# A change to a kernel

A Trainium2 kernel in Tile for eight cores. Each change is traced through the code before it is run; then its result is given, and at the end why.

## The inputs

From the reference program:

~~~python
D_MODEL = 1024
BATCH = 1
SEQ = 512
DEPTH = 1
HEAD_DIM = 64
D_MIX = D_MODEL
D_MIX_A = D_MIX // 2
D_MIX_B = D_MIX - D_MIX_A
N_HEADS_A = D_MIX_A // HEAD_DIM
DIFF_QK_DIM = HEAD_DIM // 2
N_HEADS_B = D_MIX_B // HEAD_DIM
GQA_GROUP = 4
N_KV_B = N_HEADS_B // GQA_GROUP
D_FF = ((8 * D_MODEL // 3 + 127) // 128) * 128
GRID_W = 64
ROPE_THETA = 10000.0
ROPE_AXIS_DIM = HEAD_DIM // 2
N_BUCKETS = 32
MAX_DISTANCE = 128
Q_BLOCK = 128
EPS = 1e-6
COLS_QA = N_HEADS_A * 2 * DIFF_QK_DIM
COLS_KA = N_HEADS_A * 2 * DIFF_QK_DIM
COLS_VA = N_HEADS_A * HEAD_DIM
COLS_QB = N_HEADS_B * HEAD_DIM
COLS_KB = N_KV_B * HEAD_DIM
COLS_VB = N_KV_B * HEAD_DIM
D_IN_PROJ = COLS_QA + COLS_KA + COLS_VA + COLS_QB + COLS_KB + COLS_VB
kernel_name = "hybrid_diffattn_gqa_axialrope_macaron"
_first_inputs = setup_float32
_narrow_inputs = setup_float32
~~~

The reference program's inputs, by name, type and shape, before any split over the cores:

~~~text
x: bfloat16 [1, 512, 1024]
ffn1_norm: bfloat16 [1, 1024]
ffn1_w_gate: bfloat16 [1, 1024, 2816]
ffn1_w_up: bfloat16 [1, 1024, 2816]
ffn1_w_down: bfloat16 [1, 2816, 1024]
mix_norm: bfloat16 [1, 1024]
w_in: bfloat16 [1, 1024, 2304]
lambda_q1: bfloat16 [1, 32]
lambda_k1: bfloat16 [1, 32]
lambda_q2: bfloat16 [1, 32]
lambda_k2: bfloat16 [1, 32]
diff_subln: bfloat16 [1, 64]
q_norm: bfloat16 [1, 64]
k_norm: bfloat16 [1, 64]
rel_bias: bfloat16 [32, 8]
w_out: bfloat16 [1, 1024, 1024]
ffn2_norm: bfloat16 [1, 1024]
ffn2_w_gate: bfloat16 [1, 1024, 2816]
ffn2_w_up: bfloat16 [1, 1024, 2816]
ffn2_w_down: bfloat16 [1, 2816, 1024]
final_norm: bfloat16 [1024]
~~~

## The kernel

This version passes the check below.

~~~python
import math
from contextlib import ExitStack
import numpy as np
import ml_dtypes
import concourse.bass as bass
from concourse import mybir
F32 = mybir.dt.float32
BF = mybir.dt.bfloat16
HF = mybir.dt.float16
AF = mybir.ActivationFunctionType
OP = mybir.AluOpType
AX = mybir.AxisListType
EPS = 1e-6
def input_shard_spec():
    return {
        "x": (None, "core_a", None),
        "ffn1_w_gate": (None, None, ("core_b", "hbm")),
        "ffn1_w_up": (None, None, ("core_b", "hbm")),
        "ffn1_w_down": (None, ("core_b", "hbm"), None),
        "ffn2_w_gate": (None, None, ("core_b", "hbm")),
        "ffn2_w_up": (None, None, ("core_b", "hbm")),
        "ffn2_w_down": (None, ("core_b", "hbm"), None),
        "rel_bias": (None, ("core_a", "core_b", "hbm")),
    }
def _consts():
    bf, hf = ml_dtypes.bfloat16, np.float16
    c = {}
    ident = np.eye(128)
    blk = np.zeros((128, 128))
    blk[:64, :64] = 1
    blk[64:, 64:] = 1
    sel2 = np.zeros((128, 4, 128))
    for R in range(8):
        for q in range(16):
            for h in range(4):
                sel2[R * 16 + q, h, (R // 4) * 64 + q * 4 + h] = 1
    c["cb"] = np.concatenate([blk, ident[::-1]], axis=1).astype(bf)
    c["cs"] = sel2.reshape(128, 512).astype(bf)
    rot = np.zeros((128, 128))
    for i in range(0, 128, 2):
        rot[i + 1, i] = -1.0
        rot[i, i + 1] = 1.0
    pos = np.arange(512)
    inv = 10000.0 ** (-np.arange(0, 32, 2, dtype=np.float32) / 32)
    ang = np.concatenate([(pos // 64)[:, None] * inv, (pos % 64)[:, None] * inv], axis=1)
    ang = np.repeat(ang, 2, axis=1).T
    sel1 = np.zeros((128, 32))
    for R in range(8):
        for q in range(16):
            sel1[R * 16 + q, (R // 4) * 16 + q] = 1
    c["csel"] = sel1.astype(hf)
    c["cf"] = np.concatenate([rot, np.concatenate([np.cos(ang)] * 2), np.concatenate([np.sin(ang)] * 2)], axis=1).astype(hf)
    rel = 511 - np.arange(1024)
    n = np.abs(rel)
    nf = np.maximum(n, 1).astype(np.float32)
    large = 8 + (np.log(nf / np.float32(8)) / np.float32(math.log(16)) * np.float32(8)).astype(np.int32)
    large = np.minimum(large, 15)
    bk = np.where(rel > 0, 16, 0) + np.where(n < 8, n, large)
    c["coh"] = (bk.reshape(128, 8)[:, :, None] == np.arange(32)).astype(bf)
    c["cpair"] = np.kron(np.eye(32), np.ones((4, 4))).astype(np.float32)
    return c
def kernel(tc, ins, outs):
    with tc.manual_schedule():
        _body(tc, ins, outs)
ORDER = """
pB x1g0 lam qk x1g7 x1g5 kz0 kz1 x1g2 S20 x1g1 qr TP01 x1g3 S00 M20 x1g6 sqB prot t1 S10 M00 E20 S31 pV M10 E00 x1g4
t2 E10 M31 pssB S30 t3 rB S21 DA31 vT S01 TA20 M21 TA00 XA20 TP31 qkB XA00 TA31 M30 pvt E21 S11 kBT TP11 M01 vb SB1
E30 TA21 M11 DA01 SB0 TA10 XA31 MB1 DA11 TQ0 TA01 XA10 MB0 SB3 DB1 XA01 TA11 MB3 TA30 DB0 XA11 SB2 AA0 MB2 XA30 DB3
TQ1 TB0 O10 AA1 XA21 RR0 RA0 DB2 AA3 CA0 O11 TB1 EB0 OA0 AA2 RR1 RA1 QA0 TQ3 O13 CA1 EB1 OA1 TB3 RR3 RA3 AB0 QA1 O12 TQ2 CA3
EB3 RR2 RA2 TB2 OA3 AB1 rA1 CA2 RB0 AB3 QA3 Y1 RB1 EB2 OA2 nA1 Y0 QA2 OB0 RB3 OB1 AB2 nA0 OB3 OT1 rA3 RB2 OT0
OX1 nA3 OX0 nA2 OB2 OT3 OT2 OX3 OX2
"""
def _body(tc, ins, outs):
    nc = tc.nc
    out = outs[0]
    V, A, T, G, SP = nc.vector, nc.scalar, nc.tensor, nc.gpsimd, nc.sync
    cst = _consts()
    with ExitStack() as es:
        wp = es.enter_context(tc.sbuf_pool(name="wp", bufs=1))
        sb = es.enter_context(tc.sbuf_pool(name="sb", bufs=1))
        wk = es.enter_context(tc.sbuf_pool(name="wk", bufs=4))
        ps = es.enter_context(tc.psum_pool(name="ps", bufs=1))
        def bank(shape, dtype=F32, name="bank"):
            return ps.tile(shape, dtype, tag="bank", bufs=6, name=name)
        def aux(shape, dtype=F32, name="aux"):
            return ps.tile(shape, dtype, tag="aux", bufs=2, name=name)
        def sync_dep(inst, on):
            tc.add_manual_dep(inst.ins, on.ins.name,
                              mybir.DependencyInfo(mybir.DependencyClass.Sync, mybir.DependencyReason.DATA), reason="pace")
        def const(name, dt, eng, after=None):
            arr = cst[name]
            d = nc.inline_tensor(arr, name=name)
            tl = sb.tile(list(arr.shape), dt, name=name)
            i = eng.dma_start(out=tl[:], in_=d[:])
            if after is not None:
                sync_dep(i, after)
            return tl
        A.preload_act_table_set("natural_log_exp_and_others")
        wz = sb.tile([128, 512], BF, name="wz")
        V.memset(wz[:], 0.0)
        grow = sb.tile([24, 128], BF, name="grow")
        G.dma_start(out=grow[0:8, :], in_=ins["ffn1_norm"][0].rearrange("(c p) -> c p", p=128))
        ident = sb.tile([128, 128], BF, name="ident")
        G.memset(ident[:], 0.0)
        G.affine_select(out=ident[:], in_=ident[:], compare_op=OP.not_equal, fill=1.0, base=0,
                        pattern=[[-1, 128]], channel_multiplier=1)
        rb = sb.tile([128, 1, 32], BF, name="rb")
        G.dma_start(out=rb[:, 0, :], in_=bass.AP(ins["rel_bias"], 0, [[0, 128], [1, 32]]))
        G.dma_start(out=grow[8:16, :], in_=ins["mix_norm"][0].rearrange("(c p) -> c p", p=128))
        G.dma_start(out=grow[16:24, :], in_=ins["ffn2_norm"][0].rearrange("(c p) -> c p", p=128))
        xt = [sb.tile([128, 1024], BF, name=f"x{t}") for t in range(2)]
        def load_x(h):
            for t in range(2):
                SP.dma_start(out=xt[t][:, h * 512:(h + 1) * 512], in_=ins["x"][0, t * 128:(t + 1) * 128, h * 512:(h + 1) * 512])
        load_x(0)
        wgu1 = wp.tile([128, 8, 1408], BF, name="wgu1", tag="wgu")
        def load_gu(dst, wg, wu, groups, first=None):
            for lo, hi in groups:
                r = slice(lo * 128, hi * 128)
                q = [SP.dma_start(out=dst[:, lo:hi, 0:704], in_=wg[0, r, :].rearrange("(c p) f -> p c f", p=128)),
                     SP.dma_start(out=dst[:, lo:hi, 768:1408], in_=wu[0, r, 0:640].rearrange("(c p) f -> p c f", p=128))]
                if hi == 8:
                    q.append(SP.dma_start(out=dst[:, :, 704:768], in_=wu[0, :, 640:704].rearrange("(c p) f -> p c f", p=128)))
                if first is not None:
                    for i in q:
                        sync_dep(i, first)
        def load_d(dst, wd):
            for lo, hi in ((0, 2), (2, 5)):
                SP.dma_start(out=dst[:, lo:hi, :], in_=wd[0, lo * 128:hi * 128, :].rearrange("(b p) d -> p b d", p=128))
            SP.dma_start(out=dst[64:128, 5, :], in_=wd[0, 640:704, :])
        load_gu(wgu1, ins["ffn1_w_gate"], ins["ffn1_w_up"], ((0, 1),))
        load_x(1)
        load_gu(wgu1, ins["ffn1_w_gate"], ins["ffn1_w_up"], ((1, 2), (2, 3), (3, 4), (4, 5), (5, 6), (6, 8)))
        ones = sb.tile([128, 128], BF, name="ones")
        G.memset(ones[:], 1.0)
        wd1 = wp.tile([128, 6, 1024], BF, name="wd1")
        G.memset(wd1[0:64, 5, :], 0.0)
        load_d(wd1, ins["ffn1_w_down"])
        coh = const("coh", BF, SP)
        sel1 = const("csel", HF, SP)[:]
        pid = SP.partition_id()
        kvo = SP.snap((pid // 4) * 64)
        ho = SP.snap(pid * 64)
        wi = wp.tile([128, 8, 384], BF, name="wi")
        w_in = ins["w_in"][0]
        offs = [ho, 512 + ho, 1536 + ho, 2048 + kvo, 1024 + ho, 2176 + kvo]
        def load_wi(k):
            return SP.dma_start(out=wi[:, :, k * 64:(k + 1) * 64],
                                in_=w_in[:, bass.ds(offs[k], 64)].rearrange("(c p) f -> p c f", p=128))
        for k in range(5):
            load_wi(k)
        epst = sb.tile([128, 2], F32, name="epst")
        G.memset(epst[:, 0:1], EPS)
        G.memset(epst[:, 1:2], EPS / 16)
        onesh = sb.tile([128, 128], HF, name="onesh")
        G.memset(onesh[:], 1.0)
        e0 = sb.tile([128, 1], F32, name="e0")
        G.memset(e0[:], 1.0 / 128)
        gsf = sb.tile([128, 1], F32, name="gsf")
        G.memset(gsf[64:128], 1.0)
        wd2 = wp.tile([128, 6, 1024], BF, name="wd2")
        G.memset(wd2[0:64, 5, :], 0.0)
        hT = sb.tile([128, 6, 256], HF, name="hT")
        G.memset(hT[0:64, 5, :], 0.0)
        h2 = sb.tile([128, 6, 256], BF, name="h2")
        G.memset(h2[0:64, 5, :], 0.0)
        rc1 = [[sb.tile([128, 512], HF, name=f"rc1_{t}{d}") for d in range(2)] for t in range(2)]
        hall = [[sb.tile([128, 8, 128], HF, name=f"hall{t}{k}") for k in range(2)] for t in range(2)]
        rall = [sb.tile([128, 8, 32], HF, name=f"rall{t}") for t in range(2)]
        oall = sb.tile([128, 8, 64], BF, name="oall")
        xall = [sb.tile([128, 8, 32 * n], BF, name=f"xall{k}") for k, n in enumerate((2, 2, 4))]
        rall2 = sb.tile([128, 8, 32], F32, name="rall2")
        rc2 = [[sb.tile([128, 512], BF, name=f"rc2_{t}{d}") for d in range(2)] for t in range(2)]
        fall = [sb.tile([128, 8, 256], BF, name=f"fall{k}") for k in range(2)]
        flat = [rc1[t][d] for t in range(2) for d in range(2)] + hall[0] + hall[1] + rall + [oall] + xall + [rall2] + \
               [rc2[t][d] for t in range(2) for d in range(2)] + fall
        cc = es.enter_context(tc.collective(replica_groups=[list(range(8))], shared_outs=[x[:] for x in flat], sems=len(flat)))
        sem_of = {id(x): s for x, s in zip(flat, cc.sems)}
        def send(dst, src, **pat):
            s = sem_of[id(dst)]
            n = cc.remote_dma_broadcast_einops(dst[:], src, remote_sem=s, **pat)
            cc.wait_inc(s, n, acquire=[dst[:]])
        lamv = sb.tile([128, 4, 32], BF, name="lamv")
        for k, nm in enumerate(["lambda_q1", "lambda_k1", "lambda_q2", "lambda_k2"]):
            G.dma_start(out=lamv[:, k, :], in_=ins[nm][0:1, :].broadcast_to([128, 32]))
        gqk = sb.tile([128, 1], BF, name="gqk")
        G.dma_start(out=gqk[0:64], in_=ins["q_norm"][0].rearrange("(p o) -> p o", o=1))
        G.dma_start(out=gqk[64:128], in_=ins["k_norm"][0].rearrange("(p o) -> p o", o=1))
        gsl = sb.tile([128, 1], BF, name="gsl")
        G.dma_start(out=gsl[0:64], in_=ins["diff_subln"][0].rearrange("(p o) -> p o", o=1))
        gf = sb.tile([128, 256], BF, name="gf")
        cb = const("cb", BF, SP)
        blk, flip = cb[:, 0:128], cb[:, 128:256]
        kz = [sb.tile([128, 512], HF, name=f"kz{m}") for m in range(3)]
        for m in range(3):
            G.memset(kz[m][:], 0.0)
        x2z = sb.tile([128, 8, 2, 32, 4], BF, name="x2z")
        G.memset(x2z[:], 0.0)
        vb = sb.tile([128, 4, 2, 65], BF, name="vb")
        G.memset(vb[:], 1.0)
        gqf = sb.tile([128, 1], F32, name="gqf")
        rotg = sb.tile([128, 128], HF, name="rotg")
        cosg = sb.tile([128, 512], HF, name="cosg")
        def lnexp(outt, ss, scale, eps=0):
            A.activation(out=outt, in_=ss, func=AF.Ln, bias=epst[0:ss.shape[0], eps:eps + 1], scale=scale)
            A.activation(out=outt, in_=outt, func=AF.Exp, scale=-0.5)
        def warm(n, name):
            pw = bank([128, 512], name=name)
            for _ in range(n):
                T.matmul(pw[:], lhsT=wz[:, 0:128], rhs=wz[:], start=True, stop=True, skip_group_check=True)
        warm(5, "pw0")
        ss0 = sb.tile([128, 3], F32, name="ss0")
        junk = sb.tile([128, 1024], BF, name="junk", tag="junk0")
        junkv = sb.tile([128, 1024], BF, name="junkv", tag="junk1")
        xnT = sb.tile([128, 8, 256], HF, name="xnT")
        gT = sb.tile([128, 3, 8], F32, name="gT")
        g1f = sb.tile([128, 8], F32, name="g1f")
        pg = aux([128, 8], BF, name="pg")
        pT0a, pT1 = [bank([128, 4, 256], BF, name=f"pT{k}") for k in range(2)]
        pT0b = aux([128, 4, 256], BF, name="pT0b")
        def transpose_x(pT, cs):
            for t in range(2):
                for c in cs:
                    T.transpose(pT[:, c % 4, t * 128:(t + 1) * 128], xt[t][:, c * 128:(c + 1) * 128], ident[:])
        A.activation(out=junk[:, 0:512], in_=xt[0][:, 0:512], func=AF.Square, accum_out=ss0[:, 0:1])
        T.transpose(pg[:], grow[0:8, :], ident[0:8, 0:8])
        V.tensor_scalar(out=g1f[:], in0=pg[:], scalar1=1.0 / 16, scalar2=None, op0=OP.mult)
        for pT, cs in ((pT0a, (0, 1)), (pT0b, (2, 3))):
            transpose_x(pT, cs)
            for c in cs:
                V.tensor_scalar(out=xnT[:, c, :], in0=pT[:, c, :], scalar1=g1f[:, c:c + 1], scalar2=None, op0=OP.mult)
        r0 = sb.tile([128, 2], F32, name="r0")
        r16 = sb.tile([128, 2], F32, name="r16")
        dg = sb.tile([128, 2, 128], HF, name="dg")
        r128 = sb.tile([128, 2], F32, name="r128")
        def second_half():
            transpose_x(pT1, range(4, 8))
            for c in range(4, 8):
                A.activation(out=xnT[:, c, :], in_=pT1[:, c % 4, :], func=AF.Copy, scale=g1f[:, c:c + 1])
            A.activation(out=junk[:, 512:1024], in_=xt[0][:, 512:1024], func=AF.Square, accum_out=ss0[:, 2:3])
            V.tensor_tensor_reduce(out=junkv[:], in0=xt[1][:], in1=xt[1][:], scale=1.0, scalar=0.0,
                                   op0=OP.mult, op1=OP.add, accum_out=ss0[:, 1:2])
            V.tensor_tensor(out=ss0[:, 0:1], in0=ss0[:, 0:1], in1=ss0[:, 2:3], op=OP.add)
            lnexp(r0[:], ss0[:, 0:2], 1.0 / 1024)
            A.preload_act_table_set("silu_and_others")
            V.tensor_scalar(out=r16[:], in0=r0[:], scalar1=16.0, scalar2=None, op0=OP.mult)
            for t in range(2):
                V.tensor_scalar(out=dg[:, t, :], in0=ident[:], scalar1=r16[:, t:t + 1], scalar2=None, op0=OP.mult)
            V.tensor_scalar(out=r128[:], in0=r0[:], scalar1=128.0, scalar2=None, op0=OP.mult)
        def gu(acc, w, rhs, b, c):
            o = acc[b][:] if b < 5 else acc[b][:]
            if b < 5:
                T.matmul(o[:, 0:256], lhsT=w[:, c, b * 128:(b + 1) * 128], rhs=rhs(c),
                         start=(c == 0), stop=(c == 7), skip_group_check=True)
                return T.matmul(o[:, 256:512], lhsT=w[:, c, 768 + b * 128:896 + b * 128], rhs=rhs(c),
                         start=False, stop=(c == 7), skip_group_check=True)
            else:
                T.matmul(o[:, 0:256], lhsT=w[:, c, 640:768], rhs=rhs(c),
                         start=(c == 0), stop=(c == 7), skip_group_check=True)
        def finish(acc, b, rbt, ht, hs):
            lo = 0 if b < 5 else 64
            n = 128 if b < 5 else 64
            tg = wk.tile([128, 256], F32, name="tg", tag="e0")
            V.tensor_tensor(out=tg[lo:128], in0=acc[b][0:n, 0:256], in1=rbt[0:n, :], op=OP.mult)
            s = wk.tile([128, 256], F32, name="sg", tag="e1")
            A.activation(out=s[lo:128], in_=tg[lo:128], func=AF.Silu)
            def second():
                u = acc[b][:, 256:512] if b < 5 else acc[b][64:128, 0:256]
                V.scalar_tensor_tensor(out=ht[lo:128, b, :], in0=s[lo:128], scalar=hs, in1=u, op0=OP.mult, op1=OP.mult)
            return second
        def swiglu(w, rhs, rbt, ht, hs, KO, mids, post=None):
            acc = [bank([128, 512], name=f"acc{b}") for b in range(6)]
            for c in range(KO):
                for b in range(5):
                    i = gu(acc, w, rhs, b, c)
                if c in mids:
                    mids[c]()
            if post is not None:
                post(i)
            prev = None
            for b in range(6):
                for c in range(KO if b < 5 else 0, 8):
                    gu(acc, w, rhs, b, c)
                nxt = finish(acc, b, rbt, ht, hs)
                if prev is not None:
                    prev()
                prev = nxt
            prev()
        rb1 = sb.tile([128, 256], F32, name="rb1")
        gmx = sb.tile([128, 8, 1], F32, name="gmx")
        bvec = sb.tile([128, 8], BF, name="bvec")
        bdram = nc.dram_tensor("bias_vec", [1024], BF)
        bw = sb.tile([128, 896], BF, name="bw")
        def mid1():
            pg = aux([128, 24], BF, name="pg")
            T.transpose(pg[:], grow[:], ident[0:24, 0:24])
            V.tensor_copy(out=gT[:].rearrange("p k c -> p (k c)"), in_=pg[:])
            V.tensor_scalar(out=gmx[:, :, 0], in0=gT[:, 1, :], scalar1=1.0 / 16, scalar2=None, op0=OP.mult)
            prb = aux([128, 256], name="prb")
            for t in range(2):
                T.matmul(prb[:, t * 128:(t + 1) * 128], lhsT=onesh[:], rhs=dg[:, t, :], start=True, stop=True, skip_group_check=True)
            V.tensor_copy(out=rb1[:], in_=prb[:])
        def bias_out():
            A.dma_start(out=bdram[:].rearrange("(p j) -> p j", j=8), in_=bvec[:])
            A.dma_start(out=bw[:], in_=bass.AP(bdram, 0, [[1, 128], [1, 896]]))
        def bias_vec():
            bsel = sb.tile([128, 8, 32], F32, name="bsel")
            G.tensor_tensor(out=bsel[:], in0=coh[:], in1=rb[:].broadcast_to([128, 8, 32]), op=OP.mult)
            bsum = sb.tile([128, 8], F32, name="bsum")
            V.tensor_reduce(out=bsum[:], in_=bsel[:], axis=AX.X, op=OP.add)
            V.tensor_copy(out=bvec[:], in_=bsum[:])
        swiglu(wgu1, lambda c: xnT[:, c, :], rb1, hT, 0.25, 6, {0: second_half, 4: mid1})
        G.tensor_scalar(out=gqf[0:64], in0=gqk[0:64], scalar1=0.125, scalar2=None, op0=OP.mult)
        G.tensor_scalar(out=gqf[64:128], in0=gqk[64:128], scalar1=1.0, scalar2=None, op0=OP.mult)
        G.tensor_scalar(out=gsf[0:64], in0=gsl[0:64], scalar1=0.8, scalar2=None, op0=OP.mult)
        A.preload_act_table_set("natural_log_exp_and_others")
        part1 = [[sb.tile([128, 512], HF, name=f"part1_{t}{d}", tag=f"part{t}{d}") for d in range(2)] for t in range(2)]
        x1p = [bank([128, 8, 2, 16], name=f"x1p{t}") for t in range(2)]
        x1v = [x1p[t][:].rearrange("p c a q -> p c (a q)") for t in range(2)]
        hnT = sb.tile([128, 2, 8, 32], HF, name="hnT")
        sq1 = sb.tile([128, 2, 8, 32], BF, name="sq1")
        x1s = sb.tile([128, 8, 64], F32, name="x1s")
        r1 = sb.tile([128, 2, 32], HF, name="r1")
        r1f = sb.tile([128, 2, 32], F32, name="r1f")
        rnat = sb.tile([128, 512], HF, name="rnat")
        bt = sb.tile([128, 896], F32, name="bt")
        gate = []
        def down1(t, d, bs, pd):
            for b in bs:
                i = T.matmul(pd[:], lhsT=hT[:, b, t * 128:(t + 1) * 128], rhs=wd1[:, b, d * 512:(d + 1) * 512],
                             start=(b == 0), stop=(b == 5))
            return i
        def share1(t, d, pd):
            V.scalar_tensor_tensor(out=part1[t][d][:], in0=pd[:], scalar=r128[:, t:t + 1],
                                   in1=xt[t][:, d * 512:(d + 1) * 512], op0=OP.mult, op1=OP.add)
            send(rc1[t][d], part1[t][d][:], rearrange="R (S q) f -> S (R q) f")
        def send_h(t, k):
            send(hall[t][k], hnT[:, t, 4 * k:4 * k + 4].rearrange("p c f -> p (c f)"), repeat="R p f -> S p R f")
        def gather_x1(t):
            for c in range(8):
                T.matmul(x1p[t][:, c, :, :], lhsT=rc1[t][c // 4][:, (c % 4) * 128:(c % 4 + 1) * 128], rhs=sel1, start=True, stop=True, skip_group_check=True)
            for k in range(2):
                ck = slice(4 * k, 4 * k + 4)
                V.tensor_tensor(out=hnT[:, t, ck], in0=x1v[t][:, ck], in1=gmx[:, ck].broadcast_to([128, 4, 32]), op=OP.mult)
                if k == 0 or t == 1:
                    send_h(t, k)
            A.activation(out=sq1[:, t], in_=x1v[t], func=AF.Square, scale=1.0 / 16)
        def norm_x1(t):
            pss = aux([128, 32], name="pss1")
            for c in range(8):
                gate.append(T.matmul(pss[:], lhsT=ones, rhs=sq1[:, t, c, :], start=(c == 0), stop=(c == 7)))
            A.activation(out=r1f[:, t], in_=pss[:], func=AF.Ln, bias=epst[:, 1:2], scale=1.0 / 1024)
            A.activation(out=r1[:, t], in_=r1f[:, t], func=AF.Exp, scale=-0.5)
            send(rall[t], r1[:, t], repeat="R p f -> S p R f")
            for a in range(2):
                A.activation(out=x1s[:, :, (2 * a + t) * 16:(2 * a + t + 1) * 16], in_=x1v[t][:, :, a * 16:(a + 1) * 16], func=AF.Copy, scale=0.25)
        def nat_r(t):
            for a in range(2):
                V.tensor_copy(out=rnat[:, (2 * a + t) * 128:(2 * a + t + 1) * 128].rearrange("p (r i) -> p r i", r=8),
                              in_=rall[t][:].rearrange("p r (a i) -> p a r i", a=2)[:, a])
        def proj(p, k, t, cs=range(8)):
            po = p[:].rearrange("p (a t r i) -> p t a r i", a=2, t=2, r=8)[:, t]
            for c in cs:
                T.matmul(po, lhsT=wi[:, c, k * 128:(k + 1) * 128],
                         rhs=hall[t][c // 4][:].rearrange("p r (c a i) -> p c a r i", a=2, i=16)[:, c % 4],
                         start=(c == 0), stop=(c == 7), skip_group_check=True)
        pd = bank([128, 512], name="pd1")
        down1(0, 0, range(5), pd)
        pdn = bank([128, 512], name="pd1")
        down1(0, 1, range(2), pdn)
        bias_vec()
        bias_out()
        down1(0, 0, range(5, 6), pd)
        share1(0, 0, pd)
        down1(0, 1, range(2, 6), pdn)
        share1(0, 1, pdn)
        pd = bank([128, 512], name="pd1")
        down1(1, 0, range(1), pd)
        sync_dep(load_wi(5), down1(1, 0, range(1, 4), pd))
        down1(1, 0, range(4, 6), pd)
        share1(1, 0, pd)
        for h in range(2):
            hs = slice(512 + h * 256, 768 + h * 256)
            pd = bank([128, 256], name="pd1h")
            for b in range(6):
                T.matmul(pd[:], lhsT=hT[:, b, 128:256], rhs=wd1[:, b, hs], start=(b == 0), stop=(b == 5))
            V.scalar_tensor_tensor(out=part1[1][1][:, h * 256:(h + 1) * 256], in0=pd[:], scalar=r128[:, 1:2],
                                   in1=xt[1][:, hs], op0=OP.mult, op1=OP.add)
            if h == 0:
                gather_x1(0)
        send(rc1[1][1], part1[1][1][:], rearrange="R (S q) f -> S (R q) f")
        send_h(0, 1)
        norm_x1(0)
        pbt = []
        for lo, hi in ((0, 4), (4, 7)):
            pb = aux([128, 512], name="pbt")
            for j in range(lo, hi):
                T.matmul(pb[:, (j - lo) * 128:(j - lo + 1) * 128], lhsT=bw[:, 768 - 128 * j:896 - 128 * j], rhs=flip,
                         start=True, stop=True, skip_group_check=True)
            pbt.append(pb)
        A.activation(out=bt[:, 0:512], in_=pbt[0][:], func=AF.Copy)
        cf = const("cf", HF, SP, gate[-1])
        rot, cos, sin = cf[:, 0:128], cf[:, 128:640], cf[:, 640:1152]
        pA = bank([128, 512], name="pA")
        pV = bank([128, 512], name="pV")
        pB = bank([128, 512], name="pB")
        lo, hi = range(4), range(4, 8)
        proj(pA, 0, 0, lo)
        gather_x1(1)
        A.activation(out=bt[:, 512:896], in_=pbt[1][:, 0:384], func=AF.Copy)
        proj(pB, 1, 0, lo)
        proj(pV, 2, 0, lo)
        norm_x1(1)
        G.tensor_scalar(out=rotg[:], in0=rot, scalar1=gqf[:], scalar2=None, op0=OP.mult)
        G.tensor_scalar(out=cosg[:], in0=cos, scalar1=gqf[:], scalar2=None, op0=OP.mult)
        proj(pA, 0, 0, hi)
        nat_r(0)
        lsum = sb.tile([128, 2], F32, name="lsum")
        ljunk = sb.tile([128, 32], F32, name="ljunk")
        for k in range(2):
            V.tensor_tensor_reduce(out=ljunk[:], in0=lamv[:, 2 * k, :], in1=lamv[:, 2 * k + 1, :], scale=1.0, scalar=0.0,
                                   op0=OP.mult, op1=OP.add, accum_out=lsum[:, k:k + 1])
        lexp = sb.tile([128, 2], F32, name="lexp")
        A.activation(out=lexp[:], in_=lsum[:], func=AF.Exp)
        nat_r(1)
        proj(pA, 0, 1)
        wo = wp.tile([128, 8, 1024], BF, name="wo")
        for lo in (0, 64):
            i = SP.dma_start(out=wo[lo:lo + 64], in_=ins["w_out"][0, lo * 8:lo * 8 + 512, :].rearrange("(r p) d -> p r d", p=64))
            sync_dep(i, gate[-1])
        wgu2 = wp.tile([128, 8, 1408], BF, name="wgu2", tag="wgu")
        load_gu(wgu2, ins["ffn2_w_gate"], ins["ffn2_w_up"], ((0, 2), (2, 4), (4, 6), (6, 8)), gate[-1])
        sync_dep(SP.dma_start(out=wd2[:, 0:2, :], in_=ins["ffn2_w_down"][0, 0:256, :].rearrange("(b p) d -> p b d", p=128)), gate[-1])
        sync_dep(SP.dma_start(out=wd2[:, 2:4, :], in_=ins["ffn2_w_down"][0, 256:512, :].rearrange("(b p) d -> p b d", p=128)), gate[-1])
        nlam = sb.tile([128, 1], F32, name="nlam")
        x1g = sb.tile([128, 8, 64], F32, name="x1g")
        qk = sb.tile([128, 512], HF, name="qk")
        qr = sb.tile([128, 512], HF, name="qr")
        sqB = sb.tile([128, 512], BF, name="sqB")
        vT = sb.tile([128, 512], BF, name="vT")
        rB = sb.tile([128, 512], HF, name="rB")
        rBf = sb.tile([128, 512], F32, name="rBf", tag="junk0")
        t1 = sb.tile([128, 512], HF, name="t1")
        t2 = sb.tile([128, 512], HF, name="t2")
        t3 = sb.tile([128, 512], HF, name="t3")
        qkB = sb.tile([128, 512], HF, name="qkB")
        rz = sb.tile([128, 4, 3], F32, name="rz")
        c2 = sb.tile([128, 4], F32, name="c2")
        nm = sb.tile([128, 4, 3], F32, name="nm")
        oA = sb.tile([128, 4, 64], F32, name="oA")
        o1 = sb.tile([128, 4, 65], F32, name="o1")
        ez = sb.tile([128, 4], F32, name="ez")
        junkm = sb.tile([128, 512], BF, name="junkm", tag="junk1")
        osb = sb.tile([128, 4, 128], BF, name="osb")
        osend = sb.tile([128, 8, 4, 16], BF, name="osend")
        sqA = sb.tile([128, 64], BF, name="sqA")
        ssA = sb.tile([128, 4], F32, name="ssA")
        rA = sb.tile([128, 4], F32, name="rA")
        st = {}
        ops = {}
        def op(name, eng, dur, deps, alloc=(), free=()):
            def deco(f):
                ops[name] = f
                return f
            return deco
        @op("lam", "V", 0.14, [])
        def _():
            V.tensor_tensor(out=nlam[:], in0=lexp[:, 1:2], in1=lexp[:, 0:1], op=OP.subtract)
            V.tensor_scalar(out=nlam[:], in0=nlam[:], scalar1=-0.2, scalar2=None, op0=OP.add)
        @op("pB", "PE", 1.57, [])
        def _():
            proj(pB, 1, 0, hi)
            proj(pB, 1, 1)
        @op("pV", "PE", 1.57, ["pB"])
        def _():
            proj(pV, 2, 0, hi)
            proj(pV, 2, 1)
        @op("vT", "V", 0.6, ["pV"], free=("bank",))
        def _():
            V.tensor_tensor(out=vT[:], in0=pV[:], in1=rnat[:], op=OP.mult)
        @op("pvt", "PE", 0.25, ["vT"], alloc=("aux",))
        def _():
            st["pvt"] = aux([128, 4, 128], BF, name="pvt")
            for g in range(4):
                T.transpose(st["pvt"][:, g, :], vT[:, g * 128:(g + 1) * 128], ident[:])
        @op("vb", "A", 0.5, ["pvt"], free=("aux",))
        def _():
            A.activation(out=vb[:, :, :, 0:64], in_=st["pvt"][:].rearrange("p g (h v) -> p g h v", h=2), func=AF.Copy)
        @op("qk", "V", 0.6, [], free=("bank",))
        def _():
            V.scalar_tensor_tensor(out=qk[:], in0=pA[:], scalar=32 ** -0.25, in1=rnat[:], op0=OP.mult, op1=OP.mult)
        @op("kz0", "V", 0.2, ["qk"])
        def _():
            V.tensor_copy(out=kz[0][0:32, :], in_=qk[64:96, :])
        @op("kz1", "A", 0.52, ["qk"])
        def _():
            A.activation(out=kz[1][32:64, :], in_=qk[96:128, :], func=AF.Copy)
        @op("qr", "V", 0.6, ["pB"], free=("bank",))
        def _():
            V.tensor_tensor(out=qr[:], in0=pB[:], in1=rnat[:], op=OP.mult)
        @op("sqB", "A", 0.52, ["qr"])
        def _():
            A.activation(out=sqB[:], in_=qr[:], func=AF.Square)
        @op("t1", "G", 1.1, ["qr"])
        def _():
            G.tensor_tensor(out=t1[:], in0=qr[:], in1=cosg[:], op=OP.mult)
        @op("prot", "PE", 0.27, ["qr"], alloc=("bank",))
        def _():
            st["prot"] = bank([128, 512], name="prot")
            T.matmul(st["prot"][:], lhsT=rotg[:], rhs=qr[:], start=True, stop=True)
        @op("t2", "V", 0.6, ["prot"], free=("bank",))
        def _():
            V.tensor_tensor(out=t2[:], in0=st["prot"][:], in1=sin, op=OP.mult)
        @op("t3", "V", 0.335, ["t1", "t2"])
        def _():
            V.tensor_tensor(out=t3[:], in0=t1[:], in1=t2[:], op=OP.add)
        @op("pssB", "PE", 0.27, ["sqB"], alloc=("bank",))
        def _():
            st["pssB"] = bank([128, 512], name="pssB")
            T.matmul(st["pssB"][:], lhsT=blk, rhs=sqB[:], start=True, stop=True)
        @op("rB", "A", 1.1, ["pssB"], free=("bank",))
        def _():
            A.activation(out=rBf[:], in_=st["pssB"][:], func=AF.Ln, bias=epst[:, 0:1], scale=1.0 / 64)
            A.activation(out=rB[:], in_=rBf[:], func=AF.Exp, scale=-0.5)
        @op("qkB", "V", 0.335, ["t3", "rB"])
        def _():
            V.tensor_tensor(out=qkB[:], in0=t3[:], in1=rB[:], op=OP.mult)
        @op("kBT", "V", 0.2, ["qkB"])
        def _():
            V.tensor_copy(out=kz[2][0:64, :], in_=qkB[64:128, :])
        for c in range(8):
            @op(f"x1g{c}", "G", 0.41, [])
            def _(c=c):
                G.tensor_scalar(out=x1g[:, c, :], in0=x1s[:, c, :], scalar1=gT[:, 2, c:c + 1], scalar2=None, op0=OP.mult)
        FLIP = {(0, 1), (1, 1), (3, 1)}
        def av(pO, eT, rev, h):
            for kb in range(4):
                T.matmul(pO, lhsT=eT[:, 3 - kb if rev else kb, :], rhs=vb[:, kb, h, :], start=(kb == 0), stop=(kb == 3), skip_group_check=True)
        for g in range(4):
            sl = slice(g * 128, (g + 1) * 128)
            for m in (0, 1):
                @op(f"S{g}{m}", "PE", 0.27, [f"kz{m}"], alloc=("bank",))
                def _(g=g, m=m, sl=sl):
                    pS = bank([128, 512], name="pS")
                    T.matmul(pS[:], lhsT=qk[:, sl], rhs=kz[m][:], start=True, stop=True)
                    st["S", g, m] = pS
                if (g, m) in FLIP:
                    @op(f"M{g}{m}", "V", 0.61, [f"S{g}{m}"], free=("bank",))
                    def _(g=g, m=m):
                        V.tensor_tensor_reduce(out=junkm[:], in0=st["S", g, m][:], in1=bt[:, 384 - 128 * g:896 - 128 * g], scale=-1.0, scalar=3.0e38,
                                               op0=OP.add, op1=OP.min, accum_out=nm[:, g, m:m + 1])
                    @op(f"DA{g}{m}", "G", 0.575, [f"M{g}{m}"], alloc=("D",))
                    def _(g=g, m=m):
                        D = wk.tile([128, 1, 128], BF, name="D")
                        G.tensor_scalar(out=D[:, 0, :], in0=ident[:], scalar1=nm[:, g, m:m + 1], scalar2=None, op0=OP.mult)
                        st["D", g, m] = D
                    @op(f"TP{g}{m}", "PE", 0.527, [f"kz{m}"], alloc=("bank",))
                    def _(g=g, m=m, sl=sl):
                        pE = bank([128, 4, 128], name="pEa")
                        T.matmul(pE[:], lhsT=flip, rhs=bw[:, 128 * g:128 * g + 512], start=True, stop=False, skip_group_check=True)
                        for j in range(4):
                            T.matmul(pE[:, j, :], lhsT=kz[m][:, (3 - j) * 128:(4 - j) * 128], rhs=qk[:, sl], start=False, stop=False, skip_group_check=True)
                        st["TA", g, m] = pE
                    @op(f"TA{g}{m}", "PE", 0.263, [f"DA{g}{m}", f"TP{g}{m}"], free=("D",))
                    def _(g=g, m=m):
                        T.matmul(st["TA", g, m][:], lhsT=ones[:], rhs=st["D", g, m][:].broadcast_to([128, 4, 128]), start=False, stop=True, skip_group_check=True)
                    @op(f"XA{g}{m}", "A", 0.5, [f"TA{g}{m}"], alloc=(f"eT{m}",), free=("bank",))
                    def _(g=g, m=m):
                        eT = wk.tile([128, 4, 128], BF, tag=f"eT{m}", name="eT")
                        A.activation(out=eT[:], in_=st["TA", g, m][:], func=AF.Exp)
                        st["XA", g, m] = eT
                    continue
                @op(f"M{g}{m}", "V", 0.61, [f"S{g}{m}"], alloc=("sb",), free=("bank",))
                def _(g=g, m=m):
                    sbias = wk.tile([128, 512], F32, name="sbias")
                    V.tensor_tensor_reduce(out=sbias[:], in0=st["S", g, m][:], in1=bt[:, 384 - 128 * g:896 - 128 * g], scale=-1.0, scalar=3.0e38,
                                           op0=OP.add, op1=OP.min, accum_out=nm[:, g, m:m + 1])
                    st["b", g, m] = sbias
                @op(f"E{g}{m}", "A", 0.62, [f"M{g}{m}"], alloc=(f"e{m}",), free=("sb",))
                def _(g=g, m=m):
                    e = wk.tile([128, 512], BF, tag=f"e{m}", name="e")
                    A.activation(out=e[:], in_=st["b", g, m][:], func=AF.Exp, scale=-1.0, bias=nm[:, g, m:m + 1])
                    st["e", g, m] = e
                @op(f"TA{g}{m}", "PE", 0.25, [f"E{g}{m}"], alloc=("aux",), free=(f"e{m}",))
                def _(g=g, m=m):
                    pE = aux([128, 4, 128], BF, name="pE")
                    for kb in range(4):
                        T.transpose(pE[:, kb, :], st["e", g, m][:, kb * 128:(kb + 1) * 128], ident[:])
                    st["TA", g, m] = pE
                @op(f"XA{g}{m}", "A", 0.48, [f"TA{g}{m}"], alloc=(f"eT{m}",), free=("aux",))
                def _(g=g, m=m):
                    eT = wk.tile([128, 4, 128], BF, tag=f"eT{m}", name="eT")
                    A.activation(out=eT[:], in_=st["TA", g, m][:], func=AF.Copy)
                    st["XA", g, m] = eT
            @op(f"AA{g}", "PE", 0.27, [f"XA{g}0", f"XA{g}1", "vb"], alloc=("bank",), free=("eT0", "eT1"))
            def _(g=g):
                pO = bank([128, 2, 65], name="pO")
                for m in range(2):
                    av(pO[:, m, :], st["XA", g, m], (g, m) in FLIP, 0)
                st["AA", g] = pO
            @op(f"O1{g}", "A", 0.105, [f"AA{g}"])
            def _(g=g):
                A.activation(out=o1[:, g, :], in_=st["AA", g][:, 0, :], func=AF.Copy)
            @op(f"RA{g}", "G", 0.08, [f"O1{g}"])
            def _(g=g):
                z1 = o1[:, g, 64:65]
                G.tensor_scalar(out=ez[:, g:g + 1], in0=z1, scalar1=z1, scalar2=EPS, op0=OP.mult, op1=OP.mult)
            @op(f"RR{g}", "V", 0.071, [f"AA{g}"])
            def _(g=g):
                V.reciprocal(out=rz[:, g, 1:2], in_=st["AA", g][:, 1, 64:65])
            @op(f"CA{g}", "V", 0.07, [f"O1{g}", f"RR{g}", "lam"])
            def _(g=g):
                V.tensor_scalar(out=c2[:, g:g + 1], in0=o1[:, g, 64:65], scalar1=nlam[:], scalar2=rz[:, g, 1:2], op0=OP.mult, op1=OP.mult)
            @op(f"OA{g}", "V", 0.196, [f"CA{g}"], free=("bank",))
            def _(g=g):
                V.scalar_tensor_tensor(out=oA[:, g, :], in0=st["AA", g][:, 1, 0:64], scalar=c2[:, g:g + 1], in1=o1[:, g, 0:64], op0=OP.mult, op1=OP.add)
            @op(f"QA{g}", "V", 0.145, [f"OA{g}", f"RA{g}"])
            def _(g=g):
                V.tensor_tensor_reduce(out=sqA[:], in0=oA[:, g, :], in1=oA[:, g, :], scale=1.0 / 64, scalar=ez[:, g:g + 1],
                                       op0=OP.mult, op1=OP.add, accum_out=ssA[:, g:g + 1])
            if g % 2:
                @op(f"rA{g}", "A", 0.33, [f"QA{g}", f"QA{g - 1}"])
                def _(g=g):
                    A.activation(out=rA[:, g - 1:g + 1], in_=ssA[:, g - 1:g + 1], func=AF.Ln)
                    A.activation(out=rA[:, g - 1:g + 1], in_=rA[:, g - 1:g + 1], func=AF.Exp, scale=-0.5)
            @op(f"nA{g}", "V", 0.163, [f"rA{g | 1}"])
            def _(g=g):
                V.tensor_scalar(out=osb[:, g, 0:64], in0=oA[:, g, :], scalar1=rA[:, g:g + 1], scalar2=None, op0=OP.mult)
            @op(f"SB{g}", "PE", 0.27, ["kBT"], alloc=("bank",))
            def _(g=g, sl=sl):
                pS = bank([128, 512], name="pS")
                T.matmul(pS[:], lhsT=qkB[:, sl], rhs=kz[2][:], start=True, stop=True)
                st["SB", g] = pS
            @op(f"MB{g}", "V", 0.6, [f"SB{g}"], free=("bank",))
            def _(g=g):
                V.tensor_reduce(out=nm[:, g, 2:3], in_=st["SB", g][:], axis=AX.X, op=OP.max, negate=True)
            @op(f"DB{g}", "G", 0.575, [f"MB{g}"], alloc=("D",))
            def _(g=g):
                D = wk.tile([128, 1, 128], BF, name="D")
                G.tensor_scalar(out=D[:, 0, :], in0=ident[:], scalar1=nm[:, g, 2:3], scalar2=None, op0=OP.mult)
                st["D", g] = D
            @op(f"TQ{g}", "PE", 0.264, ["kBT"], alloc=("bank",))
            def _(g=g, sl=sl):
                pE = bank([128, 4, 128], name="pEb")
                for kb in range(4):
                    T.matmul(pE[:, kb, :], lhsT=kz[2][:, kb * 128:(kb + 1) * 128], rhs=qkB[:, sl], start=(kb == 0), stop=False, skip_group_check=True)
                st["TB", g] = pE
            @op(f"TB{g}", "PE", 0.263, [f"DB{g}", f"TQ{g}"], free=("D",))
            def _(g=g):
                T.matmul(st["TB", g][:], lhsT=ones[:], rhs=st["D", g][:].broadcast_to([128, 4, 128]), start=False, stop=True, skip_group_check=True)
            @op(f"EB{g}", "A", 0.5, [f"TB{g}"], alloc=("eT2",), free=("bank",))
            def _(g=g):
                eT = wk.tile([128, 4, 128], BF, tag="eT2", name="eT")
                A.activation(out=eT[:], in_=st["TB", g][:], func=AF.Exp)
                st["XB", g] = eT
            @op(f"AB{g}", "PE", 0.14, [f"EB{g}", "vb"], alloc=("bank",), free=("eT2",))
            def _(g=g):
                pO = bank([128, 65], name="pO")
                av(pO[:], st["XB", g], 0, 1)
                st["AB", g] = pO
            @op(f"RB{g}", "V", 0.08, [f"AB{g}"])
            def _(g=g):
                V.reciprocal(out=rz[:, g, 2:3], in_=st["AB", g][:, 64:65])
            @op(f"OB{g}", "A", 0.16, [f"RB{g}"], free=("bank",))
            def _(g=g):
                A.activation(out=osb[:, g, 64:128], in_=st["AB", g][:, 0:64], func=AF.Copy, scale=rz[:, g, 2:3])
            @op(f"OT{g}", "PE", 0.1, [f"nA{g}", f"OB{g}"], alloc=("aux",))
            def _(g=g):
                pOT = aux([128, 128], BF, name="pOT")
                T.transpose(pOT[:], osb[:, g, :], ident[:])
                st["OT", g] = pOT
            @op(f"OX{g}", "A" if g < 3 else "V", 0.2, [f"OT{g}"], free=("aux",))
            def _(g=g):
                if g < 3:
                    A.activation(out=osend[:, :, g, :], in_=st["OT", g][:].rearrange("p (s i) -> p s i", s=8), func=AF.Copy, scale=gsf[:])
                    return
                V.tensor_scalar(out=osend[:, :, g, :], in0=st["OT", g][:].rearrange("p (s i) -> p s i", s=8), scalar1=gsf[:], scalar2=None, op0=OP.mult)
        for k, d in enumerate(("EB3", "AB3")):
            @op(f"Y{k}", "PE", 0.264, [d], alloc=("bank",), free=("bank",))
            def _():
                warm(1, "pwY")
        for name in ORDER.split():
            ops.pop(name)()
        send(oall, osend[:].rearrange("p s g i -> p s (g i)"), rearrange="R p S f -> S p R f")
        warm(4, "pw3")
        pYs = [bank([128, 2, 64], name=f"pY{k}") for k in range(4)]
        xs = [sb.tile([128, 2, 4, n, 32], BF, name=f"xs{k}", tag=("part00", "part01", "junk1")[k]) for k, n in enumerate((2, 2, 4))]
        x2 = sb.tile([128, 8, 64], F32, name="x2")
        sq2 = sb.tile([128, 8, 64], BF, name="sq2")
        for c in range(8):
            for r in range(8):
                T.matmul(pYs[c // 2][:, c % 2, :], lhsT=wo[:, r, c * 128:(c + 1) * 128], rhs=oall[:, r, :],
                         start=(r == 0), stop=(r == 7), skip_group_check=True)
        for k, cs in enumerate(((0, 1), (2, 3), (4, 5, 6, 7))):
            for c in cs:
                V.scalar_tensor_tensor(out=xs[k][:, :, 0, c - cs[0], :], in0=pYs[c // 2][:, c % 2, :].rearrange("p (a t) -> p a t", a=2), scalar=gT[:, 2, c:c + 1],
                                       in1=x1g[:, c, :].rearrange("p (a t) -> p a t", a=2), op0=OP.mult, op1=OP.add)
            A.activation(out=xs[k][:, :, 3, :, :], in_=xs[k][:, :, 0, :, :], func=AF.Copy)
            for j in (1, 2):
                V.tensor_copy(out=xs[k][:, :, j, :, :], in_=xs[k][:, :, 0, :, :])
            send(xall[k], xs[k][:].rearrange("p a j c t -> p (a j) (c t)"), rearrange="R p S f -> S p R f")
        for k in range(2):
            ck = slice(4 * k, 4 * k + 4)
            for m in (2 * k, 2 * k + 1):
                V.tensor_tensor(out=x2[:, 2 * m:2 * m + 2, :], in0=pYs[m][:], in1=x1s[:, 2 * m:2 * m + 2, :], op=OP.add)
            A.activation(out=sq2[:, ck, :], in_=x2[:, ck, :], func=AF.Square)
        warm(4, "pw4")
        def rhs2(c):
            k = min(c // 2, 2)
            return xall[k][:].rearrange("p r (c t i) -> p c t r i", t=2, i=16)[:, c - 2 * k]
        rb2 = sb.tile([128, 256], F32, name="rb2")
        rcol = sb.tile([128, 2], F32, name="rcol")
        late = []
        def post2(i):
            q = [SP.dma_start(out=wd2[64:128, 5, :], in_=ins["ffn2_w_down"][0, 640:704, :]),
                 SP.dma_start(out=wd2[:, 4, :], in_=ins["ffn2_w_down"][0, 512:640, :]),
                 SP.dma_start(out=gf[:], in_=bass.AP(ins["final_norm"], 0, [[0, 32], [256, 4], [1, 256]]))]
            late.extend([const("cs", BF, SP)[:], const("cpair", F32, SP)])
            for k in q:
                sync_dep(k, i)
        def mid2():
            pss = aux([128, 64], name="pss2")
            for c in range(8):
                T.matmul(pss[:], lhsT=ones, rhs=sq2[:, c, :], start=(c == 0), stop=(c == 7))
            r2 = sb.tile([128, 64], F32, name="r2")
            lnexp(r2[:], pss[:], 1.0 / 1024)
            A.preload_act_table_set("silu_and_others")
            rs2 = sb.tile([128, 2, 4, 32], F32, name="rs2")
            for j in range(4):
                V.tensor_copy(out=rs2[:, :, j, :], in_=r2[:].rearrange("p (a t) -> p a t", a=2))
            send(rall2, rs2[:].rearrange("p a j t -> p (a j) t"), rearrange="R p S f -> S p R f")
            V.tensor_copy(out=rb2[:].rearrange("p (t r i) -> p t r i", t=2, r=8), in_=rall2[:].rearrange("p r (t i) -> p t r i", t=2))
        swiglu(wgu2, rhs2, rb2, h2, 1.0, 4, {1: mid2}, post2)
        for t in range(2):
            for a in range(2):
                for h in range(4):
                    G.tensor_copy(out=x2z[:, 2 * h:2 * h + 2, t, a * 16:(a + 1) * 16, h], in_=x2[:, 2 * h:2 * h + 2, (2 * a + t) * 16:(2 * a + t + 1) * 16])
        sel2, pair = late
        A.preload_act_table_set("natural_log_exp_and_others")
        prc = aux([128, 2], name="prc")
        for t in range(2):
            T.matmul(prc[:, t:t + 1], lhsT=rb2[:, t * 128:(t + 1) * 128], rhs=e0[:], start=True, stop=True, skip_group_check=True)
        V.tensor_scalar(out=rcol[:], in0=prc[:], scalar1=0.5, scalar2=None, op0=OP.mult)
        part2 = [[sb.tile([128, 512], BF, name=f"part2_{t}{d}", tag=f"part{t}{d}") for d in range(2)] for t in range(2)]
        def resid2(t):
            pf = aux([128, 256], name="pf")
            for c in range(8):
                T.matmul(pf[:, (c % 2) * 128:(c % 2 + 1) * 128], lhsT=x2z[:, c, t].rearrange("p x h -> p (x h)"), rhs=ident[:],
                         start=(c == 0), stop=False, skip_group_check=True)
            return pf
        def down2(t, d, order):
            pds = [bank([128, 256], name="pd2") for h in range(2)]
            for h, b in order:
                pd = pds[h]
                T.matmul(pd[:], lhsT=h2[:, b, t * 128:(t + 1) * 128], rhs=wd2[:, b, d * 512 + h * 256:d * 512 + (h + 1) * 256],
                         start=(b == 0), stop=(b == 5))
                if b < 5:
                    continue
                if h == 0:
                    V.tensor_scalar(out=part2[t][d][:, 0:256], in0=pd[:], scalar1=rcol[:, t:t + 1], scalar2=None, op0=OP.mult)
                else:
                    A.activation(out=part2[t][d][:, 256:512], in_=pd[:], func=AF.Copy, scale=rcol[:, t:t + 1])
            send(rc2[t][d], part2[t][d][:], rearrange="R (S q) f -> S (R q) f")
        def sum2(t, d, pf):
            for h in range(2):
                T.matmul(pf[:], lhsT=sel2[:, (2 * d + h) * 128:(2 * d + h + 1) * 128], rhs=rc2[t][d][:, h * 256:(h + 1) * 256],
                         start=False, stop=(d == 1 and h == 1), skip_group_check=True)
        ssf = sb.tile([128, 2], F32, name="ssf")
        rf = sb.tile([128, 2], F32, name="rf")
        junkf = sb.tile([128, 256], BF, name="junkf")
        fo = sb.tile([128, 2, 256], BF, name="fo")
        def square(t, pf):
            A.activation(out=junkf[:], in_=pf[:], func=AF.Square, accum_out=ssf[:, t:t + 1])
        def pairs(t):
            pp = bank([128, 1], name="pp")
            T.matmul(pp[:], lhsT=pair[:], rhs=ssf[:, t:t + 1], start=True, stop=True)
            lnexp(rf[:, t:t + 1], pp[:], 1.0 / 1024)
        def final(t, pf):
            V.scalar_tensor_tensor(out=fo[:, t], in0=pf[:], scalar=rf[:, t:t + 1], in1=gf[:], op0=OP.mult, op1=OP.mult)
            send(fall[t], fo[:, t], repeat="R p f -> S p R f")
            for a in range(2):
                (SP if a == 0 or t == 0 else A).dma_start(
                    out=bass.AP(out, (2 * a + t) * 131072, [[256, 64], [16384, 8], [1, 256]]), in_=fall[t][a * 64:(a + 1) * 64, :, :])
        for t, d in ((0, 0), (0, 1), (1, 0), (1, 1)):
            down2(t, d, [(0, b) for b in range(5)] + [(1, b) for b in range(5)] + [(0, 5), (1, 5)] if t == d == 0 else
                  [(h, b) for h in range(2) for b in range(6)])
        pf0 = resid2(0)
        sum2(0, 0, pf0)
        sum2(0, 1, pf0)
        square(0, pf0)
        pf1 = resid2(1)
        pairs(0)
        sum2(1, 0, pf1)
        final(0, pf0)
        sum2(1, 1, pf1)
        square(1, pf1)
        pairs(1)
        final(1, pf1)
~~~

## The check

Each version is built for the chip and then run in the instruction-level simulator with its race detector on. The run must end, and the outputs must be finite and agree with the reference within bounds. A version can fail by a data race, a semaphore race, a deadlock, NaN or inf, wrong values, a read of memory that it has not written, or a refusal by the build. The simulator fills memory that was never written with NaN and refuses most reads of bytes that still belong to an earlier tile. Tile gives a tile its slot at its first write; tiles of one tag take their slots in the order in which the code first writes them, while other ready work may be reordered; a deadlock over slots is found when the kernel is built.

## Change 1, to the kernel above

~~~diff
--- before.py
+++ after.py
@@ -390,7 +390,9 @@
                 gather_x1(0)
         send(rc1[1][1], part1[1][1][:], rearrange="R (S q) f -> S (R q) f")
         send_h(0, 1)
+        warm(1, "pw5")
         norm_x1(0)
+        warm(3, "pw6")
         pbt = []
         for lo, hi in ((0, 4), (4, 7)):
             pb = aux([128, 512], name="pbt")
@@ -398,7 +400,7 @@
                 T.matmul(pb[:, (j - lo) * 128:(j - lo + 1) * 128], lhsT=bw[:, 768 - 128 * j:896 - 128 * j], rhs=flip,
                          start=True, stop=True, skip_group_check=True)
             pbt.append(pb)
-        A.activation(out=bt[:, 0:512], in_=pbt[0][:], func=AF.Copy)
+        gather_x1(1)
         cf = const("cf", HF, SP, gate[-1])
         rot, cos, sin = cf[:, 0:128], cf[:, 128:640], cf[:, 640:1152]
         pA = bank([128, 512], name="pA")
@@ -406,11 +408,11 @@
         pB = bank([128, 512], name="pB")
         lo, hi = range(4), range(4, 8)
         proj(pA, 0, 0, lo)
-        gather_x1(1)
+        norm_x1(1)
+        A.activation(out=bt[:, 0:512], in_=pbt[0][:], func=AF.Copy)
         A.activation(out=bt[:, 512:896], in_=pbt[1][:, 0:384], func=AF.Copy)
         proj(pB, 1, 0, lo)
         proj(pV, 2, 0, lo)
-        norm_x1(1)
         G.tensor_scalar(out=rotg[:], in0=rot, scalar1=gqf[:], scalar2=None, op0=OP.mult)
         G.tensor_scalar(out=cosg[:], in0=cos, scalar1=gqf[:], scalar2=None, op0=OP.mult)
         proj(pA, 0, 0, hi)
~~~

### Trace

1. The diff in order.
   - Hunk 1 adds `warm(1, "pw5")` before `norm_x1(0)` and `warm(3, "pw6")` after it: two tiles of tag `bank` (bufs=6), with PE matmuls on `wz`.
   - Hunk 2 removes the copy of `pbt[0]` into `bt[:, 0:512]` from its place after the `pbt` loop, and puts `gather_x1(1)` there, ahead of `cf` and `pA`. This touches `x1p[1]`, `hnT`, `sq1`, and `hall[1]` sends.
   - Hunk 3 puts `norm_x1(1)` where `gather_x1(1)` stood, then the `bt[:, 0:512]` copy, then the existing `bt[:, 512:896]` copy. It drops the later `norm_x1(1)`. This touches tag `aux` (bufs=2), `r1`, `r1f`, `rall[1]`, `x1s` and `gate`.

2. Warm tiles: are the operands written, and do six banks suffice? `V.memset(wz[:], 0.0)` covers all 512 columns at the start. Each warm matmul has `start=True`, and nobody reads the result, so the tile ends with its last matmul. First writes in `bank` here run pw5, pw6, x1p1, pA, pB, pV, with x1p0 held from earlier and the last pd1h half ending at its V read. The long-lived tiles are x1p0, x1p1, pA, pB and pV, which is five of six. The sixth rotates through short-lived tiles whose readers are written before the next tile that needs the slot. No shortage.

3. Does the earlier `gather_x1(1)` read unwritten data? It reads `rc1[1][0]` and `rc1[1][1]`. The sends are `send(rc1[t][d], ...)` in `share1(1, 0, pd)` and `send(rc1[1][1], part1[1][1][:], ...)`, both still above it. Each send ends in `cc.wait_inc(s, n, acquire=[dst[:]])` on a semaphore of its own. `gmx` comes from `mid1`. Closed.

4. Does `gate` still order the loads? `cf` takes `gate[-1]` after `norm_x1(0)` has appended 8 matmuls. `norm_x1(1)` still precedes the `wo`, `wgu2` and `wd2` loads, so their `gate[-1]` is again its last matmul. `sq1[:, 1]` is written by the Square in `gather_x1(1)`, which precedes `norm_x1(1)`. Nothing lost here.

5. Tag `aux`, two slots, by hand.
   - `norm_x1(0)`: pss1 (first) takes a slot, say a0. Its reader, the Ln on A, follows directly.
   - Loop trip 1: pbt[0] is written by four matmuls, j=0..3, in a1. Its only reader is `A.activation(out=bt[:, 0:512], in_=pbt[0][:], ...)`.
   - Loop trip 2: pbt[1] is written by three matmuls, j=4..6, in a0 once the first Ln has read pss1. Its only reader is `A.activation(out=bt[:, 512:896], in_=pbt[1][:, 0:384], ...)`.
   - Next first write on `aux`: pss1 (second), in `norm_x1(1)`, `T.matmul(pss[:], lhsT=ones, rhs=sq1[:, t, c, :], start=(c == 0), ...)`.

6. Which slot can the second pss1 take? a0 and a1 hold pbt[1] and pbt[0]. Before the change both `bt` copies stood ahead of `norm_x1(1)`, so both tiles had been read by then. Now both copies stand after the whole of `norm_x1(1)`, so neither slot has been freed at that point of the code.

7. Can the ACT queue reach the copies anyway? In written order ACT runs the Square of `gather_x1(1)`, then in `norm_x1(1)` the Ln `in_=pss[:]`, the Exp, two x1s copies, and only then the two `bt` copies. The Ln needs the eight pss matmuls. The first of those needs a slot from pbt[0] or pbt[1]. Those slots are freed by `bt` copies that stand behind the Ln on the same queue. The Trainium skill states that ScalarE's queue is strict FIFO, so a copy cannot overtake the blocked Ln once issued in that order. The chain is Ln → pss matmul → slot → bt copy → Ln, a closed cycle.

8. Could reordering before issue break it? The bt copies have no data dependence on the Ln, so a scheduler free to hoist them would escape. But the body runs under `with tc.manual_schedule()`, and `ORDER` with its `alloc`/`free` notes is written as a hand-made issue order. That points to code order being kept. The same-tag rule also prevents taking a later aux tile first, and does not help here.

9. Remaining places: the `bt` copies still precede every `M{g}{m}` reader, `x1s` is written before the `x1g` ops, and `rall[1]` is sent before `nat_r(1)`. These hold, so the slot cycle of step 7 is the only fault. It does not depend on timing or data, only on the written order being kept. The forecast is a deadlock over the two `aux` slots, met already at build.

Verdict before the run: it deadlocks (chance of passing: 9 in 100).

### Result

The version deadlocked.

~~~text
concourse.bass_interp.DeadlockException: Deadlock detected!
Tile pss1_563 (needed by I-564, InstMatmult from kernel.py::351) is waiting for a slot of tag 'aux' of pool 'ps' (bufs=2); all of that tag's slots are held by pbt_530, pbt_535.
If the tiles on a line above must be live at the same time, raise bufs= for their tag or give some of them another tag.
Core 0, ins I-565, InstMatmult from kernel.py::351 deadlocked waiting for instruction I-564, InstMatmult from kernel.py::351 to start in instruction I-565
Core 0, ins I-566, InstMatmult from kernel.py::351 deadlocked waiting for instruction I-565, InstMatmult from kernel.py::351 to start in instruction I-566
Core 0, ins I-572, InstActivation from kernel.py::352 deadlocked waiting for instruction I-571, InstMatmult from kernel.py::351 to complete in instruction I-572
Core 0, ins I-573, InstActivation from kernel.py::353 deadlocked waiting for instruction I-572, InstActivation from kernel.py::352 to complete in instruction I-573
Core 0, ins I-574, InstRemoteDMABroadcastHostgenTriggerAnt from kernel.py::181 deadlocked waiting for instruction I-573, InstActivation from
~~~

## Trying a fix

Step 7 found this cycle. The message's pss1_563 is the second pss1, first written by I-564; pbt_530 and pbt_535 are pbt[0] and pbt[1], holding both aux slots. One copy ahead of norm_x1(1) supplies the missing slot; the copy of bt[:, 0:512] suffices, leaving the other where it stands.

~~~diff
--- before.py
+++ after.py
@@ -409,6 +409,6 @@
         lo, hi = range(4), range(4, 8)
         proj(pA, 0, 0, lo)
+        A.activation(out=bt[:, 0:512], in_=pbt[0][:], func=AF.Copy)
         norm_x1(1)
-        A.activation(out=bt[:, 0:512], in_=pbt[0][:], func=AF.Copy)
         A.activation(out=bt[:, 512:896], in_=pbt[1][:, 0:384], func=AF.Copy)
         proj(pB, 1, 0, lo)
~~~

The copy of pbt[0] waits for its four matmuls and frees one of the two aux slots before the second pss1 is written; pbt[1] keeps the other until its own copy. No later aux tile precedes that copy. Long-lived bank tiles number five of six, leaving one for the warm tiles. gather_x1(1) still follows its sends, and gate keeps its order. A second fault hidden by the first is unlikely. Chance of passing: 94 in 100.

The patched version passed the check.

The run confirms that freeing one `aux` slot before the second pss1 cures the fault; the patched version was not run on a chip. It gives up only this: the copy of `bt[:, 0:512]` again precedes that Ln on the ScalarE. Moving the copy of `bt[:, 512:896]` instead would also free a slot. "Long-lived bank tiles number five of six" is false: in code order at most three of the five are live together.

## Why change 1 failed

The rule comes from the message and the check's text: a tile of a tag takes its slot at its first write, and tag `aux` has `bufs=2`. So at least one of pbt[0] and pbt[1], which hold the two slots, has to have had its last read before the second pss1 is written. Before the change both `bt` copies stood ahead of `norm_x1(1)`, and both slots were free by then.

On a chip. The build stops while the instructions are being ordered, so no program exists and nothing reaches a chip.

The trace in hindsight. The forecast before the first run was right, for the real cause. Step 6 decided it, and step 7 closed the cycle.

Step 2 is false where it says "The long-lived tiles are x1p0, x1p1, pA, pB and pV, which is five of six". x1p0's last reads are the x1s copies in `norm_x1(0)`, ahead of pw6, and x1p1's are in `norm_x1(1)`, ahead of the first write of pB. In code order at most three of those five are live together: pA, pB and pV. Its finding of no shortage stands.

Step 8 inferred from the `manual_schedule()` name and from `ORDER` that code order is kept; the result bears that out. The patched version passed, so step 9's finding of a single fault holds for the check.

To carry over. When the last read of a tile is moved later in a manually ordered kernel, or a first write of the same tag is moved earlier, list every first write of that tag that now comes before the read, and count at each the tiles still held against `bufs`.
